# A change to a kernel

A Trainium2 kernel in Tile for eight cores. Each change is traced through the code before it is run; then its result is given, and at the end why.

## The inputs

From the reference program:

~~~python
D_MODEL = 1024
BATCH = 1
SEQ = 512
DEPTH = 2
DEC_BATCH = 1
DEC_SEQ = 256
PAST_LEN = 128
GRID_W = 64
CHUNK = 128
A_WIDTH = D_MODEL // 2
A_GROUPS = 4
A_GROUP_DIM = A_WIDTH // A_GROUPS
NA_HEADS = 8
NA_HEAD_DIM = (D_MODEL - A_WIDTH) // NA_HEADS
NA_WIDTH = NA_HEADS * NA_HEAD_DIM
NA_KH_MAX = 8
NA_KW = 16
DIFF_HEADS = 8
DIFF_HEAD_DIM = D_MODEL // DIFF_HEADS // 2
DIFF_WIDTH = DIFF_HEADS * 2 * DIFF_HEAD_DIM
D_FF = 4 * D_MODEL
Q_BLOCK = 128
LN_EPS = 1e-5
DEEPNORM_ALPHA = (2 * DEPTH) ** 0.25
DEEPNORM_BETA = (8 * DEPTH) ** -0.25
kernel_name = "hybrid_gmlp_natten_diffattn_encoder"
_first_inputs = setup_float32
_narrow_inputs = setup_float32
~~~

The reference program's inputs, by name, type and shape, before any split over the cores:

~~~text
x_prompt: bfloat16 [1, 512, 1024]
x_sample: bfloat16 [1, 256, 1024]
l0_w_in: bfloat16 [1024, 2560]
l0_w_out: bfloat16 [1024, 1024]
l0_gate_ln_g: bfloat16 [512]
l0_gate_ln_b: bfloat16 [512]
l0_w_spatial: bfloat16 [4, 128, 128]
l0_b_spatial: bfloat16 [4, 128]
l0_na_rpb: bfloat16 [8, 15, 31]
l0_ln1_g: bfloat16 [1024]
l0_ln1_b: bfloat16 [1024]
l0_w_ff1: bfloat16 [1024, 4096]
l0_w_ff2: bfloat16 [4096, 1024]
l0_ln2_g: bfloat16 [1024]
l0_ln2_b: bfloat16 [1024]
l1_w_in: bfloat16 [1024, 3072]
l1_w_out: bfloat16 [1024, 1024]
l1_lambda_q1: bfloat16 [64]
l1_lambda_k1: bfloat16 [64]
l1_lambda_q2: bfloat16 [64]
l1_lambda_k2: bfloat16 [64]
l1_subln_g: bfloat16 [128]
l1_ln1_g: bfloat16 [1024]
l1_ln1_b: bfloat16 [1024]
l1_w_ff1: bfloat16 [1024, 4096]
l1_w_ff2: bfloat16 [4096, 1024]
l1_ln2_g: bfloat16 [1024]
l1_ln2_b: bfloat16 [1024]
~~~

## The kernel

This version passes the check below. Parts that the changes do not touch are left out, as marked.

~~~python
import math
import ml_dtypes
import numpy as np
from concourse import bass, mybir
from concourse.kernels.custom_comms.operand import DstId, remote_transfer
from concourse.libnrt import PhysicalAddress, get_dma_mask_from_physical, logical_to_physical_core_id
BF = mybir.dt.bfloat16
F32 = mybir.dt.float32
ACT = mybir.ActivationFunctionType
ALU = mybir.AluOpType
AX = mybir.AxisListType
ALPHA = 4 ** 0.25
LAM_INIT = 0.8 - 0.6 * math.exp(-0.3)
EPS = 1e-5
BIG = 3.0e38
# ... lines 16 to 30 left out
def send(tc, cc, sem, peers):
    for arm in tc.SwitchCoreId([mybir.EngineType.Pool], n=256):
# ... lines 33 to 38 left out
        for rank, dst, src in todo:
# ... lines 40 to 45 left out
            transfers.append(
                remote_transfer(
                    dst_ids=[DstId(rid=pa.rid, pnc=pa.pnc)],
                    dma_engine_mask=lanes,
                    remote_sem=sem.sem,
                    src=src,
                    dst=dst,
# ... lines 53 to 60 left out
def kernel(tc, ins, outs):
    nc = tc.nc
    with tc.sbuf_pool(name="sb", bufs=1) as sb, tc.psum_pool(name="ps", bufs=1) as ps, tc.tile_pool(
# ... lines 64 to 77 left out
class Kernel:
    def __init__(self, tc, nc, sb, ps, dr, ins, outs):
        self.tc, self.nc, self.sb, self.ps, self.dr, self.ins, self.outs = tc, nc, sb, ps, dr, ins, outs
        self.pe, self.dve, self.act, self.pool, self.sp = nc.tensor, nc.vector, nc.scalar, nc.gpsimd, nc.sync
        self.bulk = []
    def T(self, shape, dt, name, tag=None, bufs=None):
        kw = {}
        if tag:
            kw["tag"] = tag
        if bufs:
            kw["bufs"] = bufs
        return self.sb.tile(shape, dt, name=name, **kw)
    def bank(self, shape, dt, name):
        return self.ps.tile(shape, dt, name=name, tag="bank", bufs=8)
# ... lines 92 to 100 left out
    def wout_chunks(self, l):
        w = self.T([128, 8, 1024], BF, f"wo{l}", tag="wo")
        src = self.ins[f"l{l}_w_out"]
# ... lines 104 to 116 left out
    def w1_chunks(self, l):
        w1, chunks = [], []
        for q in range(8):
            t = self.T([128, 8, 256], BF, f"w1_{l}_{q}", tag=f"w1_{q}")
            for h in range(2):
                src = self.ins[f"l{l}_w_ff1"][512 * h : 512 * h + 512, 256 * q : 256 * q + 256]
# ... lines 123 to 125 left out
    def w2_chunks(self, l):
        w2, chunks = [], []
        for q in range(4):
            t = self.T([128, 16, 256], BF, f"w2_{l}_{q}", tag=f"w2_{q}")
            for h in range(4):
                src = self.ins[f"l{l}_w_ff2"][512 * h : 512 * h + 512, 256 * q : 256 * q + 256]
# ... lines 132 to 134 left out
    def load_all(self, chunks, gate=None):
        for out, in_ in chunks:
            self.load_bulk(out, in_, gate)
            gate = None
    def warm(self, n):
        pt = self.bank([128, 128], F32, "warm")
        for _ in range(n):
            self.pe.matmul(pt[:], self.ones[:], self.ones[:], start=True, stop=True)
    def stats_mm(self, ysq, m0=0, m1=8, stat=None):
        if stat is None:
            stat = self.bank([128, 2, 48], F32, "op_stat")
        for m in range(m0, m1):
            self.pe.matmul(stat[:], self.ones[:], ysq[:, m], start=(m == 0), stop=(m == 7))
        return stat
    def layer_norm(self, ysq, stat, gain, bias, out):
        dve, act, T = self.dve, self.act, self.T
# ... lines 151 to 156 stand in the diff
        var = T([128, 48], F32, "ln_var", bufs=2)
        dve.scalar_tensor_tensor(var[:], stat[:, 1, :], EPS, m2[:], op0=ALU.add, op1=ALU.subtract)
        lnv = T([128, 48], F32, "ln_lnv", bufs=2)
        act.activation(lnv[:], var[:], ACT.Ln)
# ... lines 161 to 170 stand in the diff
        if m0 == 0:
            self.act.activation(ysq[:, sl, 1], ysq[:, sl, 0], ACT.Square)
        else:
            self.dve.tensor_tensor(ysq[:, sl, 1], ysq[:, sl, 0], ysq[:, sl, 0], op=ALU.mult)
    def spread(self, lnc, l):
        out = []
        for v in range(4):
            t = self.T([128, 8, 48], BF, f"ln_w{l}_{v}", tag=f"ln_w{v}")
            c = 32 * l + 8 * v
            self.pool.tensor_copy(t[:], lnc[:, c : c + 8].unsqueeze(2).to_broadcast([128, 8, 48]))
            out.append(t)
        return out
    def out_proj_ln(self, l, rc, wo, xres, cols):
        tc, cc, dve = self.tc, self.cc, self.dve
        def proj(h, m0, m1, pt=None):
            if pt is None:
                pt = self.bank([128, 4, 48], F32, "op_ps")
# ... lines 188 to 194 stand in the diff
            sl = slice(m0, m1)
            a = m0 % 4
            dve.scalar_tensor_tensor(
                ysq[h][:, sl, 0], xres[h][:, sl], ALPHA, pt[:, a : a + m1 - m0], op0=ALU.mult, op1=ALU.add
            )
            self.square(ysq[h], m0, m1)
        def norm(h, stat):
            xp = self.x1p[l][h]
            self.layer_norm(ysq[h], stat, cols[0], cols[1], xp[:, 0])
            s = self.sem()
# ... lines 205 to 227 stand in the diff
            xp = self.x1p[l][h]
            m = len(sides)
            pt = self.bank([128, n, m, 48], F32, "f1_ps")
            for k0 in (0, 4):
                for b in range(n):
                    bb = n * q + b
                    for k in range(k0, k0 + 4):
                        i = pe.matmul(
                            pt[:, b],
                            w1[bb // 2][:, k, 128 * (bb % 2) : 128 * (bb % 2) + 128],
                            xp[:, sides[0] : sides[0] + m, k, :],
                            start=(k == 0 and b == 0),
                            stop=(k == 7),
                            skip_group_check=True,
                        )
            return i, pt
        def act2(h, sides, q, n, pt):
            m = len(sides)
# ... lines 246 to 257 stand in the diff
            act2(1, (0, 1), q, 4, up(1, (0, 1), q, 4)[1])
        def down(q, side, h0, nh, late=16, pt=None, blocks=(0, 1, 2, 3)):
            fresh = pt is None
            if fresh:
                pt = self.bank([128, 4, nh, 48], F32, "f2_ps")
            for k0, k1 in ((0, late), (late, 16)):
                for b in blocks:
                    w = w2[2 * q + b // 2]
                    for k in range(k0, k1):
                        pe.matmul(
# ... lines 268 to 270 left out
                            start=(fresh and k == 0 and b == blocks[0]),
# ... lines 272 to 275 left out
        def partner(q):
# ... lines 277 to 282 left out
            cc.wait_inc(s, 16, acquire=[rcv[:]])
# ... lines 284 to 289 left out
        def total(h, m0, m1, pt, t):
            sl = slice(m0, m1)
            a = slice(m0 % 4, m0 % 4 + m1 - m0)
            dve.tensor_tensor(ysq[h][:, sl, 0], t[:, a], pt[:, a, 0, :], op=ALU.add)
            self.square(ysq[h], m0, m1)
        def norm(h, stat):
            self.layer_norm(ysq[h], stat, cols[2], cols[3], dst[h][:])
        if between:
            between()
        ysq = [T([128, 8, 2, 48], BF, "op_ysq", bufs=2) for h in range(2)]
        partner(0)
        partner(1)
        p0 = down(0, 0, 0, 1)
        total(0, 0, 4, p0, resid(0, 0))
        p1 = down(1, 0, 0, 1)
        t = [[None, resid(0, 1)], [resid(1, 0), resid(1, 1)]]
        total(0, 4, 8, p1, t[0][1])
# ... lines 307 to 342 stand in the diff
        self.pe.matmul(pS[:, 0:nk], lhsT, kT[:, c0 : c0 + nk], start=True, stop=True)
# ... lines 344 to 350 stand in the diff
        return z, nm
    def soft(self, znm, nk, tag, su):
        z, nm = znm
        P = self.T([128, 512], BF, "P" + tag, bufs=3)
        self.act.activation(P[:, 0:nk], z[:, 0:nk], ACT.Exp, scale=-1.0, bias=nm[:], accum_out=su)
        return P
    def run(self):
# ... lines 358 to 365 stand in the diff
        xv = [
            fin[j][:, 0:6, :].rearrange("p a b -> p (a b)").rearrange("p (h r k t) -> p h r k t", h=2, r=8, k=4) for j in range(2)
        ]
        def xT1(h, k):
            return xv[k // 4][:, h, :, k % 4, :]
        xn = []
        def load_x(i):
            t = T([128, 1024], BF, f"xn{i}", tag="xn", bufs=6)
            src = ins["x_prompt"][0, 128 * i : 128 * i + 128] if i < 4 else ins["x_sample"][0, 128 * (i - 4) : 128 * (i - 4) + 128]
            sp.dma_start(out=t[:], in_=src)
            xn.append(t)
        win0 = T([128, 8, 5, 64], BF, "win0", tag="h")
        self.ones = ones = T([128, 128], BF, "ones")
        dve.memset(ones[:], 1.0 / 1024.0)
        self.warm(22)
        load_x(0)
        ident_d = nc.inline_tensor(np.eye(128).astype(ml_dtypes.bfloat16), name="ident_c")
        self.ident = ident = T([128, 128], BF, "ident")
# ... lines 384 to 422 left out
        sp.dma_start(out=wsp[:], in_=ins["l0_w_spatial"][0])
        bsp = T([128, 1], BF, "bsp")
        sp.dma_start(out=bsp[:], in_=ins["l0_b_spatial"][0].unsqueeze(1))
        glg = T([128, 64], BF, "glg")
        sp.dma_start(out=glg[:], in_=ins["l0_gate_ln_g"][:].partition_broadcast(128))
        glb = T([128, 64], BF, "glb")
        sp.dma_start(out=glb[:], in_=ins["l0_gate_ln_b"][:].partition_broadcast(128))
        small = []
        lnr = T([64, 128], BF, "lnr")
        for l in range(2):
            for v, nm in enumerate(("ln1_g", "ln1_b", "ln2_g", "ln2_b")):
                n = 32 * l + 8 * v
                small.append((lnr[n : n + 8], ins[f"l{l}_{nm}"][:].rearrange("(m p) -> m p", p=128)))
        lamv = []
        for nm in ("q1", "k1", "q2", "k2"):
# ... lines 438 to 457 stand in the diff
            self.cc = cc
            self.sems = list(cc.sems)
            sem = self.sem
            xT = T([128, 8, 768], BF, "xT", tag="xT")
            vu = T([128, 6, 128], F32, "vu")
            V0 = T([128, 6, 64], BF, "V0")
            def flip(i):
                c = slice(128 * i, 128 * i + 128)
                for h in range(2):
                    pt = bank([128, 4, 128], BF, "xt_ps")
                    for k in range(4):
                        kk = 4 * h + k
                        pe.transpose(pt[:, k], xn[i][:, 128 * kk : 128 * kk + 128], ident[:])
                    if h == 0:
                        act.copy(xT[:, 0:4, c], pt[:])
                    else:
                        dve.tensor_copy(xT[:, 4:8, c], pt[:])
            def proj(p):
                pv = bank([128, 2, 192], F32, "v_ps")
                for i in range(2):
                    c = slice(256 * p + 128 * i, 256 * p + 128 * i + 128)
                    for k in range(8):
                        pe.matmul(pv[:, i], xT[:, k, c], win0[:, k, 0:3, :], start=(k == 0), stop=(k == 7))
                act.activation(vu[:, 2 * p : 2 * p + 2], pv[:, :, 0:128], ACT.Gelu_apprx_tanh)
                dve.tensor_copy(V0[:, 2 * p : 2 * p + 2], pv[:, :, 128:192])
# ... lines 483 to 507 left out
            def share_stats():
                sg_ = sem()
                n = cc.remote_dma_broadcast_einops(
                    st_all[:], st[:].rearrange("p a b -> p (a b)"), remote_sem=sg_, repeat="R p f -> S p R f"
                )
                cc.wait_inc(sg_, n, acquire=[st_all[:]])
# ... lines 514 to 516 left out
            proj(0)
            flip(2)
            flip(3)
            dve.tensor_tensor(wrev[:], wrev[:], mskt[:].unsqueeze(1).to_broadcast([128, 15, 64]), op=ALU.add)
            proj(1)
# ... lines 522 to 524 left out
            proj(2)
            act.preload_act_table_set("natural_log_exp_and_others")
            pq = qk(0, 512)
            gate_stats(4, 6)
            share_stats()
            rows = T([128, 1], F32, "g_rows")
# ... lines 531 to 543 stand in the diff
            def tile_of(i):
                seq = 0 if i < 4 else 1
                c0, nk, kt0 = (0, 512, 0) if seq == 0 else (512, 256, 4)
                return i - 4 * seq, c0, nk, kt0, nk // 128
            S, P, PT = {}, {}, {}
            def na_b(i):
                a, c0, nk, kt0, nb = tile_of(i)
                S[i] = bank([128, 512], F32, "s_ps")
                pe.matmul(S[i][:, 0:nk], revt[:], wrev[:, 7 - 2 * a : 7 - 2 * a + nk // 64], start=True, stop=False)
            def na_s(i):
                a, c0, nk, kt0, nb = tile_of(i)
                if i not in S:
                    na_b(i)
# ... lines 557 to 563 stand in the diff
                a, c0, nk, kt0, nb = tile_of(i)
                P[i] = self.soft(S[i], nk, "a", su0[:, i : i + 1])
            vl = T([128, 6, 64], BF, "g_vl")
            bsf = T([128, 1], F32, "bsf")
            up = T([128, 6, 64], F32, "g_up")
            ub = T([128, 6, 64], F32, "g_ub")
            def gate_pre():
                pool.tensor_copy(bsf[:], bsp[:])
                b2 = T([128, 64], F32, "g_b2")
                pool.tensor_scalar(b2[:], glb[:], rows[:], bsf[:], op0=ALU.mult, op1=ALU.add)
                u = vu[:, :, 64:128]
                pool.tensor_tensor(ub[:], u, b2[:].unsqueeze(1).to_broadcast([128, 6, 64]), op=ALU.mult)
                pool.tensor_tensor(up[:], u, glg[:].unsqueeze(1).to_broadcast([128, 6, 64]), op=ALU.mult)
            def gate_norm():
                tot = T([128, 12], F32, "tot")
                dve.tensor_reduce(tot[:], st_all[:].rearrange("p r f -> p f r"), axis=AX.X, op=ALU.add)
                mean = T([128, 6], F32, "g_mean")
# ... lines 581 to 597 left out
            def na_flip1(i):
                a, c0, nk, kt0, nb = tile_of(i)
                S[i] = pt = bank([128, 4, 128], BF, "pt_ps")
                for b in range(nb):
                    pe.transpose(pt[:, b], P[i][:, 128 * b : 128 * b + 128], ident[:])
            def na_flip2(i):
                a, c0, nk, kt0, nb = tile_of(i)
                PT[i] = T([128, 4, 128], BF, "PT", bufs=2)
                (dve.tensor_copy if i == 4 else act.copy)(PT[i][:, 0:nb], S[i][:, 0:nb])
            def na_out1(i):
                a, c0, nk, kt0, nb = tile_of(i)
                P[i] = po = bank([128, 64], F32, "o_ps")
                for b in range(nb):
                    pe.matmul(po[:], PT[i][:, b], V0[:, kt0 + b], start=(b == 0), stop=(b == nb - 1))
            def na_out2(i):
                rs = T([128, 1], F32, "rs", bufs=4)
                dve.reciprocal(rs[:], su0[:, i : i + 1])
                dve.tensor_scalar(mtok[:, i, 64:128], P[i][:], rs[:], None, op0=ALU.mult)
            wsT = T([128, 128], BF, "wsT")
            pwt = bank([128, 128], BF, "wst_ps")
            pe.transpose(pwt[:], wsp[:], ident[:])
# ... lines 619 to 621 left out
            act.copy(wsT[:], pwt[:])
            gate_norm()
            na_s(0)
            na_s(1)
            na_bias(0)
            pq = qk(512, 256)
            gate_pre()
# ... lines 629 to 669 stand in the diff
                for h in range(2):
                    src = ins["l1_w_in"][512 * h : 512 * h + 512, bass.ds(pid * 128 + 1024 * j, 128)]
                    win1_c.append((win1[:, 4 * h : 4 * h + 4, j, :], src.rearrange("(k p) c -> p k c", p=128)))
            dist = T([128, 896], F32, "dist", tag="scr")
            pool.iota(dist[:], pattern=[[1, 896]], base=-384, channel_multiplier=-1, allow_small_or_imprecise_dtypes=True)
            q1 = T([128, 768], BF, "q1", tag="q0")
            x2 = [T([128, 8, 48], BF, f"x2_{h}") for h in range(2)]
            def gather(h, j):
                s = sem()
                n = cc.remote_dma_broadcast_einops(
                    xv[j][:, h].rearrange("p r k t -> p r (k t)"),
                    x2[h][:, 4 * j : 4 * j + 4].rearrange("p k t -> p (k t)"),
                    remote_sem=s,
                    repeat="R p f -> S p R f",
                )
                cc.wait_inc(s, n, acquire=[xv[j][:, h]])
            W = {}
            def started0(i):
                self.load_all(w2_0c[6:] + win1_c, i)
            def between0():
                W["w1"], c = self.w1_chunks(1)
                self.load_all(c[:4])
# ... lines 692 to 699 stand in the diff
                for j in range(2):
                    prod = T([128, 64], F32, f"lprod{j}")
                    ls = T([128, 1], F32, f"ls{j}")
                    dve.tensor_tensor(prod[:], lamv[2 * j][:], lamv[2 * j + 1][:], op=ALU.mult)
                    dve.tensor_reduce(ls[:], prod[:], axis=AX.X, op=ALU.add)
                    le = T([128, 1], F32, f"le{j}")
                    act.activation(le[:], ls[:], ACT.Exp)
# ... lines 707 to 735 stand in the diff
            for k in range(8):
                for j in range(3):
                    last = qkv(pts[j], j, 0, (k,))
                if k == 5:
# ... lines 740 to 858 stand in the diff
                for m in range(4):
                    pe.transpose(pt[:, m], xo[h][:, 4 * j + m], ident[:])
                f = fin[j]
                (act.copy if j or h == 0 else dve.tensor_copy)(f[row : row + 48, 0], pt[:])
                s = sem()
                send(tc, cc, s, lambda me: [] if me == 0 else [(0, f[row : row + 48, me], f[row : row + 48, 0])])
                for arm in tc.SwitchCoreId([mybir.EngineType.Pool], n=256):
                    if arm.logical % 8 == 0:
                        cc.wait_inc(s, total, acquire=[f[row : row + 48, 1:8]])
                c = slice(512 * j, 512 * j + 512)
# ... lines 869 to 872 stand in the diff
~~~

## The check

Each version is built for the chip and then run in the instruction-level simulator with its race detector on. The run must end, and the outputs must be finite and agree with the reference within bounds. A version can fail by a data race, a semaphore race, a deadlock, NaN or inf, wrong values, a read of memory that it has not written, or a refusal by the build. The simulator fills memory that was never written with NaN and refuses most reads of bytes that still belong to an earlier tile. Tile gives a tile its slot at its first write; tiles of one tag take their slots in the order in which the code first writes them, while other ready work may be reordered; a deadlock over slots is found when the kernel is built.

## Change 1, to the kernel above

~~~diff
--- before.py
+++ after.py
@@ -151,6 +151,8 @@
         mean = stat[:, 0, :]
         m2 = T([128, 48], F32, "ln_m2", bufs=2)
         act.activation(m2[:], mean, ACT.Square)
+        mb = T([128, 48], BF, "ln_mb", bufs=2)
+        act.copy(mb[:], mean)
         d = T([128, 8, 48], BF, "ln_d", bufs=2)
         sl = [slice(0, 4), slice(4, 8)]
         wide = lambda a: a.unsqueeze(1).to_broadcast([128, 4, 48])
@@ -161,10 +163,11 @@
         rstd = T([128, 48], BF, "ln_rstd", bufs=2)
         act.activation(rstd[:], lnv[:], ACT.Exp, scale=-0.5)
         for j in sl:
-            dve.tensor_tensor(d[:, j], ysq[:, j, 0], wide(mean), op=ALU.subtract)
+            dve.tensor_tensor(d[:, j], ysq[:, j, 0], wide(mb[:]), op=ALU.subtract)
+        for j in sl:
+            dve.tensor_tensor(d[:, j], d[:, j], gain[:, j], op=ALU.mult)
         for j in sl:
             dve.tensor_tensor(d[:, j], d[:, j], wide(rstd[:]), op=ALU.mult)
-            dve.tensor_tensor(d[:, j], d[:, j], gain[:, j], op=ALU.mult)
             dve.tensor_tensor(out[:, j], d[:, j], bias[:, j], op=ALU.add)
     def square(self, ysq, m0, m1):
         sl = slice(m0, m1)
@@ -188,7 +191,7 @@
             for m in range(m0, m1):
                 for r in range(8):
                     self.pe.matmul(
-                        pt[:, m % 4], wo[:, r, 128 * m : 128 * m + 128], rc[:, r, 48 * h : 48 * h + 48], start=(r == 0), stop=(r == 7)
+                        pt[:, m % 4], wo[:, r, 128 * m : 128 * m + 128], rc[h][:, r], start=(r == 0), stop=(r == 7)
                     )
             return pt
         def evac(h, m0, m1, pt):
@@ -205,23 +208,15 @@
             send(tc, cc, s, lambda me: [(me ^ 1, xp[:, 1], xp[:, 0])])
             cc.wait_inc(s, 16, acquire=[xp[:, 1]])
         ysq = [self.T([128, 8, 2, 48], BF, "op_ysq", bufs=2) for h in range(2)]
-        evac(0, 0, 4, proj(0, 0, 4))
-        evac(0, 4, 6, proj(0, 4, 6))
-        stat = self.stats_mm(ysq[0], 0, 4)
-        evac(0, 6, 8, proj(0, 6, 8))
-        self.stats_mm(ysq[0], 4, 6, stat)
-        p = proj(1, 0, 3)
-        self.stats_mm(ysq[0], 6, 8, stat)
-        proj(1, 3, 4, p)
-        p1 = proj(1, 4, 8)
-        norm(0, stat)
-        self.warm(14)
-        def second():
-            evac(1, 0, 4, p)
-            evac(1, 4, 8, p1)
-            norm(1, self.stats_mm(ysq[1]))
-        return second
-    def ffn(self, l, w1, w2, cols, dst, second, each, late, started=None, between=None):
+        state = {}
+        def project(h, m0):
+            state[m0] = proj(h, m0, m0 + 4)
+        def keep(h, m0):
+            evac(h, m0, m0 + 4, state[m0])
+        def close(h):
+            norm(h, self.stats_mm(ysq[h]))
+        return project, keep, close
+    def ffn(self, l, w1, w2, cols, dst, op, each, late, started=None, between=None):
         tc, cc, pe, act, dve, T = self.tc, self.cc, self.pe, self.act, self.dve, self.T
         hid = T([128, 16, 2, 2, 48], BF, f"h{l}", tag="h")
         def up(h, sides, q, n):
@@ -246,12 +241,17 @@
             r = T([128, n, m, 48], F32, "f1_r", bufs=3)
             act.activation(r[:], pt[:], ACT.Relu)
             dve.tensor_tensor(hid[:, n * q : n * q + n, sides[0] : sides[0] + m, h, :], r[:], r[:], op=ALU.mult)
+        project, keep, close = op
         i, pt = up(0, (0,), 0, 8)
-        second()
+        for m in (0, 4):
+            project(1, m)
+            keep(1, m)
         if started:
             started(i)
+        pt1 = up(0, (0,), 1, 8)[1]
+        close(1)
         act2(0, (0,), 0, 8, pt)
-        act2(0, (0,), 1, 8, up(0, (0,), 1, 8)[1])
+        act2(0, (0,), 1, 8, pt1)
         for q in range(2):
             act2(0, (1,), q, 8, up(0, (1,), q, 8)[1])
         for q in range(4):
@@ -307,36 +307,28 @@
         p0 = down(0, 0, 1, 1, blocks=(0, 1))
         stat = self.stats_mm(ysq[0])
         down(0, 0, 1, 1, pt=p0, blocks=(2, 3))
-        p1 = down(1, 0, 1, 1, blocks=(0, 1))
-        p2 = down(1, 0, 1, 1, blocks=(2, 3))
+        p1 = down(1, 0, 1, 1)
         norm(0, stat)
         if not late:
             each(0)
         total(1, 0, 4, p0, t[1][0])
-        total(1, 4, 6, p1, t[1][1])
-        stat = self.stats_mm(ysq[1], 0, 6)
-        total(1, 6, 8, p2, t[1][1])
-        self.stats_mm(ysq[1], 6, 8, stat)
+        total(1, 4, 8, p1, t[1][1])
         if late:
             each(0)
-        norm(1, stat)
+        norm(1, self.stats_mm(ysq[1]))
         each(1)
-    def turn(self, src_tok, seq):
-        if seq == 0:
-            self.mT = self.T([128, 8, 2, 48], BF, "mT", bufs=2)
-        n, t0, f0, f = ((4, 0, 0, 32), (2, 4, 32, 16))[seq]
-        pt = self.bank([128, n, 128], BF, "mt_ps")
-        for i in range(n):
-            self.pe.transpose(pt[:, i], src_tok[:, t0 + i], self.ident[:])
-        src = pt[:].rearrange("p i x -> p (i x)").rearrange("p (s h f) -> p s h f", s=8, h=2)
-        eng = self.act.copy if seq == 0 else self.dve.tensor_copy
-        return eng(self.mT[:, :, :, f0 : f0 + f], src)
-    def to_owner(self, rc):
+    def turn(self, src_tok, h):
+        mT = self.T([128, 8, 48], BF, "mT", bufs=4)
+        pt = self.bank([128, 3, 128], BF, "mt_ps")
+        for j, i in enumerate((2 * h, 2 * h + 1, 4 + h)):
+            self.pe.transpose(pt[:, j], src_tok[:, i], self.ident[:])
+        own = lambda a: a.rearrange("p i x -> p (i x)").rearrange("p (s f) -> p s f", s=8)
+        self.act.copy(mT[:, :, 0:32], own(pt[:, 0:2]))
+        return mT, self.dve.tensor_copy(mT[:, :, 32:48], own(pt[:, 2:3]))
+    def to_owner(self, rc, mT):
         cc = self.cc
         s = self.sem()
-        n = cc.remote_dma_broadcast_einops(
-            rc[:], self.mT[:].rearrange("p s h f -> p s (h f)"), remote_sem=s, rearrange="R p S f -> S p R f"
-        )
+        n = cc.remote_dma_broadcast_einops(rc[:], mT[:], remote_sem=s, rearrange="R p S f -> S p R f")
         cc.wait_inc(s, n, acquire=[rc[:]])
     def scores(self, lhsT, kT, c0, nk):
         pS = self.bank([128, 512], F32, "s_ps")
@@ -344,7 +336,7 @@
         return pS
     def biased(self, pS, nk, table):
         z = self.T([128, 512], F32, "z", tag="xn", bufs=6)
-        nm = self.T([128, 1], F32, "nm", bufs=8)
+        nm = self.T([128, 1], F32, "nm", bufs=16)
         self.dve.tensor_tensor_reduce(
             z[:, 0:nk], pS[:, 0:nk], table, scale=1.0, scalar=BIG, op0=ALU.add, op1=ALU.min, accum_out=nm[:]
         )
@@ -358,8 +350,7 @@
         tc, nc, ins, outs, T, bank = self.tc, self.nc, self.ins, self.outs, self.T, self.bank
         pe, dve, act, pool, sp = self.pe, self.dve, self.act, self.pool, self.sp
         st_all = T([128, 8, 12], F32, "st_all")
-        rc0 = T([128, 8, 96], BF, "rc0")
-        rc1 = T([128, 8, 96], BF, "rc1")
+        rc = [[T([128, 8, 48], BF, f"rc{l}_{h}") for h in range(2)] for l in range(2)]
         self.x1p = x1p = [[T([128, 2, 8, 48], BF, f"x1p{l}_{h}") for h in range(2)] for l in range(2)]
         self.prt = prt = [[T([128, 4, 2, 48], BF, f"prt{l}_{q}") for q in range(2)] for l in range(2)]
         fin = [T([128, 8, 512], BF, f"fin{j}") for j in range(2)]
@@ -438,20 +429,22 @@
             t = T([128, 64], BF, f"lam{nm}")
             small.append((t[:], ins[f"l1_lambda_{nm}"][:].partition_broadcast(128)))
             lamv.append(t)
-        sg = T([128, 128], BF, "sg")
-        small.append((sg[:], ins["l1_subln_g"][:].partition_broadcast(128)))
+        sg = T([128, 1], BF, "sg")
+        small.append((sg[:], ins["l1_subln_g"][:].unsqueeze(1)))
         slope_d = nc.inline_tensor(np.array([[2.0 ** -(h + 1)] for h in range(8)], np.float32), name="slope_c")
         slope = T([128, 1], F32, "slope")
         small.append((slope[:], slope_d[bass.ds(pid, 1), :].broadcast_to([128, 1])))
         epst = T([128, 1], F32, "epst")
         pool.memset(epst[:], EPS)
+        eps40 = T([128, 1], F32, "eps40")
+        pool.memset(eps40[:], EPS * 2.0 ** -40)
         b40 = T([128, 1], F32, "b40")
         pool.memset(b40[:], -20.0 * math.log(2.0))
         q0 = T([128, 768], BF, "q0", tag="q0")
         k0 = T([128, 768], BF, "k0", tag="k0")
         cm = tc.collective(
             replica_groups=GROUP,
-            shared_outs=[st_all[:], rc0[:], rc1[:]] + [t[:] for t in fin] + [t[:] for l in prt for t in l] + [t[:] for l in x1p for t in l],
+            shared_outs=[st_all[:]] + [t[:] for l in rc for t in l] + [t[:] for t in fin] + [t[:] for l in prt for t in l] + [t[:] for l in x1p for t in l],
             sems=28,
         )
         with cm as cc:
@@ -531,13 +524,12 @@
             dve.tensor_reduce(rows[:], wsp[:], axis=AX.X, op=ALU.add)
             wo0, wo0_c = self.wout_chunks(0)
             w1_0, w1_0c = self.w1_chunks(0)
-            for c in wo0_c + w1_0c[:6]:
+            for n, c in enumerate(wo0_c + w1_0c[:5]):
                 self.load_bulk(*c)
-                if small:
+                for _ in range(2 if n == 0 else 1):
                     sp.dma_start(out=small[0][0], in_=small[0][1])
                     small.pop(0)
             assert not small
-            self.load_all(w1_0c[6:8])
             w2_0, w2_0c = self.w2_chunks(0)
             mtok = T([128, 6, 128], BF, "mtok", tag="mtok")
             su0 = T([128, 6], F32, "su0")
@@ -557,7 +549,7 @@
                 pe.matmul(S[i][:, 0:nk], q0[0:64, 128 * i : 128 * i + 128], k0[0:64, c0 : c0 + nk], start=False, stop=True)
             def na_bias(i):
                 a, c0, nk, kt0, nb = tile_of(i)
-                nm = T([128, 1], F32, "nm", bufs=8)
+                nm = T([128, 1], F32, "nm", bufs=16)
                 dve.tensor_reduce(nm[:], S[i][:, 0:nk], axis=AX.X, op=ALU.min)
                 S[i] = S[i], nm
             def na_soft(i):
@@ -629,41 +621,46 @@
             xown = T([128, 2, 8, 48], BF, "xown")
             pidp = pool.partition_id()
             for h in range(2):
-                pool.tensor_copy(xown[:, h, :, 0:32], xT[:, :, bass.ds(pidp * 64 + 32 * h, 32)])
-                pool.tensor_copy(xown[:, h, :, 32:48], xT[:, :, bass.ds(pidp * 32 + (512 + 16 * h), 16)])
+                pool.tensor_copy(xown[:, h, :, 0:32], xT[:, :, bass.ds(pidp * 32 + 256 * h, 32)])
+                pool.tensor_copy(xown[:, h, :, 32:48], xT[:, :, bass.ds(pidp * 16 + (512 + 128 * h), 16)])
+            order = (0, 1, 4, 2, 3, 5)
+            def at(f, t):
+                if 0 <= t < 6:
+                    f(order[t])
             for t in range(8):
-                if t + 2 < 6:
-                    na_s(t + 2)
-                if 0 <= t - 1 < 6:
-                    na_flip1(t - 1)
-                if 0 <= t - 2:
-                    na_out1(t - 2)
-                if t + 1 < 6:
-                    na_bias(t + 1)
-                if t < 6:
-                    na_soft(t)
+                if t:
+                    at(na_s, t + 2)
+                at(na_flip1, t - 1)
+                at(na_out1, t - 2)
+                at(na_bias, t + 1)
+                at(na_soft, t)
                 if t == 0:
                     qk_copy(512, 256, pq)
-                if 0 <= t - 1 < 6:
-                    na_flip2(t - 1)
-                if 0 <= t - 2:
-                    na_out2(t - 2)
+                    na_s(4)
+                at(na_flip2, t - 1)
+                at(na_out2, t - 2)
                 if t == 3:
                     gate_mix()
+                    plc = bank([128, 64], BF, "lnc_ps")
+                    pe.transpose(plc[:], lnr[:], ident[0:64, 0:64])
+                    lnc = T([128, 64], BF, "lnc")
+                    act.copy(lnc[:], plc[:])
+                if t == 4:
+                    mT, last = self.turn(mtok, 0)
+                    self.to_owner(rc[0][0], mT)
+                    self.load_all(w1_0c[5:8], last)
+                    cols0 = self.spread(lnc, 0)
                 if t >= 4:
                     self.warm(3)
-                if t == 7:
-                    self.turn(mtok, 0)
-            last = self.turn(mtok, 1)
-            self.to_owner(rc0)
+            mT, last = self.turn(mtok, 1)
+            self.to_owner(rc[0][1], mT)
             self.load_all(w1_0c[8:] + w2_0c[:6], last)
-            plc = bank([128, 64], BF, "lnc_ps")
-            pe.transpose(plc[:], lnr[:], ident[0:64, 0:64])
-            lnc = T([128, 64], BF, "lnc")
-            act.copy(lnc[:], plc[:])
-            cols0 = self.spread(lnc, 0)
+            op0 = project, keep, close = self.out_proj_ln(0, rc[0], wo0, [xown[:, h] for h in range(2)], cols0)
+            for m in (0, 4):
+                project(0, m)
+                keep(0, m)
+            close(0)
             self.warm(14)
-            second = self.out_proj_ln(0, rc0, wo0, [xown[:, h] for h in range(2)], cols0)
             win1 = T([128, 8, 3, 128], BF, "win1", tag="xT")
             win1_c = []
             for j in range(3):
@@ -692,8 +689,8 @@
                 W["rest"] = c[4:]
                 constants()
             def constants():
-                sgf = T([128, 128], F32, "sgf")
-                pool.tensor_scalar(sgf[:], sg[:], 1.0 - LAM_INIT, None, op0=ALU.mult)
+                sgc = T([128, 1], F32, "sgc")
+                pool.tensor_scalar(sgc[:], sg[:], 1.0 - LAM_INIT, None, op0=ALU.mult)
                 W["alibi"] = alibi = T([128, 896], F32, "alibi", tag="tab")
                 act.activation(alibi[:], dist[:], ACT.Abs, scale=slope[:])
                 e = []
@@ -707,29 +704,26 @@
                     e.append(le)
                 nlam = T([128, 1], F32, "nlam")
                 dve.scalar_tensor_tensor(nlam[:], e[1][:], -LAM_INIT, e[0][:], op0=ALU.add, op1=ALU.subtract)
-                lident = T([128, 128], F32, "lident")
-                pool.tensor_scalar(lident[:], ident[:], nlam[:], None, op0=ALU.mult)
-                W["sgf"], W["nlam"], W["lident"] = sgf, nlam, lident
-            self.ffn(0, w1_0, w2_0, cols0, x2, second, lambda h: [gather(h, j) for j in range(2)], False, started=started0, between=between0)
-            w1_1, alibi, sgf, nlam, lident = W["w1"], W["alibi"], W["sgf"], W["nlam"], W["lident"]
+                W["sgc"], W["nlam"] = sgc, nlam
+            self.ffn(0, w1_0, w2_0, cols0, x2, op0, lambda h: [gather(h, j) for j in range(2)], False, started=started0, between=between0)
+            w1_1, alibi, sgc, nlam = W["w1"], W["alibi"], W["sgc"], W["nlam"]
             k1 = T([128, 768], BF, "k1", tag="k0")
             vT1 = T([128, 768], BF, "vT1", tag="PTv")
             V1 = T([128, 6, 128], BF, "V1")
-            pieces = ((0, 512, 0), (512, 256, 32))
+            pieces = ((0, 256, 0, 32), (512, 128, 32, 16))
             def nat(t, h, c0, n):
-                return t[:, c0 : c0 + n].rearrange("p (r h t) -> p r h t", r=8, h=2)[:, :, h, :]
+                return t[:, c0 + n * h : c0 + n * h + n].rearrange("p (r t) -> p r t", r=8)
             def qkv(pt, j, h, ks):
                 for k in ks:
                     i = pe.matmul(pt[:], win1[:, k, j], xT1(h, k), start=(k == 0), stop=(k == 7))
                 return i
             def qk_out(h, pq, pk):
-                for c0, n, f0 in pieces:
-                    f = n // 16
+                for c0, n, f0, f in pieces:
                     act.activation(nat(q1, h, c0, n), pq[:, :, f0 : f0 + f], ACT.Copy, scale=-0.125)
                     dve.tensor_copy(nat(k1, h, c0, n), pk[:, :, f0 : f0 + f])
             def v_out(h, pv):
-                for c0, n, f0 in pieces:
-                    act.copy(nat(vT1, h, c0, n), pv[:, :, f0 : f0 + n // 16])
+                for c0, n, f0, f in pieces:
+                    act.copy(nat(vT1, h, c0, n), pv[:, :, f0 : f0 + f])
             w2_1, w2_1c = self.w2_chunks(1)
             wo1, wo1_c = self.wout_chunks(1)
             pts = [bank([128, 8, 48], F32, f"{n}1_ps") for n in "qkv"]
@@ -740,119 +734,147 @@
                     self.load_all(W["rest"] + wo1_c + w2_1c[:1], last)
             qk_out(0, pts[0], pts[1])
             v_out(0, pts[2])
-            pts = [bank([128, 8, 48], F32, f"{n}1_ps") for n in "qkv"]
-            for k in range(8):
-                for j in range(2):
-                    qkv(pts[j], j, 1, (k,))
-            qk_out(1, pts[0], pts[1])
-            qkv(pts[2], 2, 1, range(4))
+            su1 = T([128, 2, 6], F32, "su1")
+            S, Z, P, PT, D = {}, {}, {}, {}, {}
+            def da_s(i, lo, hi):
+                a, c0, nk, kt0, nb = tile_of(i)
+                w = hi - lo
+                if w > 256:
+                    pts = [bank([128, 512], F32, "s_ps")[:, 0:w] for n in range(2)]
+                else:
+                    pt = bank([128, 2, 256], F32, "s_ps")
+                    pts = [pt[:, n, 0:w] for n in range(2)]
+                for n in range(2):
+                    r = slice(64 * n, 64 * n + 64)
+                    pe.matmul(pts[n], q1[r, 128 * i : 128 * i + 128], k1[r, c0 + lo : c0 + hi], start=True, stop=True)
+                S[i] = pts
+            def da_z(i, lo, hi):
+                a = tile_of(i)[0]
+                tab = alibi[:, 384 - 128 * a + lo : 384 - 128 * a + hi]
+                new = i not in Z
+                if new:
+                    Z[i] = [(T([128, 512], F32, "z", tag="xn", bufs=6), BIG) for n in range(2)]
+                for n in range(2):
+                    z, init = Z[i][n]
+                    nm = T([128, 1], F32, "nm", bufs=16)
+                    dve.tensor_tensor_reduce(
+                        z[:, lo:hi], S[i][n], tab, scale=1.0, scalar=init if new else init[:], op0=ALU.add, op1=ALU.min, accum_out=nm[:]
+                    )
+                    Z[i][n] = z, nm
+            def da_soft(i, n):
+                nk = tile_of(i)[2]
+                P[i, n] = self.soft(Z[i][n], nk, "ab"[n], su1[:, n, i : i + 1])
+            def da_mix(i):
+                r = T([128, 2], F32, "recip", bufs=4)
+                dve.reciprocal(r[:], su1[:, :, i])
+                D[i] = T([128, 2, 128], BF, "D", bufs=3)
+                dve.tensor_scalar(D[i][:, 0], ident[:], r[:, 0:1], None, op0=ALU.mult)
+                dve.tensor_scalar(D[i][:, 1], ident[:], r[:, 1:2], nlam[:], op0=ALU.mult, op1=ALU.mult)
+            def da_flip1(i):
+                nb = tile_of(i)[4]
+                S[i] = pt = bank([128, 4, 128], F32, "dpt_ps")
+                for b in range(nb):
+                    for n in range(2):
+                        pe.matmul(pt[:, b], P[i, n][:, 128 * b : 128 * b + 128], D[i][:, n], start=(n == 0), stop=(n == 1))
+            def da_flip2(i):
+                nb = tile_of(i)[4]
+                PT[i] = T([128, 4, 128], BF, "PT", bufs=2)
+                dve.tensor_copy(PT[i][:, 0:nb], S[i][:, 0:nb])
+            O = {}
+            def da_out(i, h, j):
+                kt0, nb = tile_of(i)[3:]
+                if j == 0:
+                    O[h] = bank([128, 384], F32, "do_ps")
+                for b in range(nb):
+                    pe.matmul(O[h][:, 128 * j : 128 * j + 128], V1[:, kt0 + b], PT[i][:, b], start=(b == 0), stop=(b == nb - 1))
+            M, Q = {}, {}
+            def rms_sq(h, c0, c1):
+                if c0 == 0:
+                    Q[h] = T([128, 384], BF, "rms_sq", bufs=2), bank([128, 384], F32, "rms_ps")
+                sq, ps = Q[h]
+                act.activation(sq[:, c0:c1], O[h][:, c0:c1], ACT.Square)
+                pe.matmul(ps[:, c0:c1], ones[:], sq[:, c0:c1], start=True, stop=True)
+            def rms_norm(h, c0, c1):
+                if c0 == 0:
+                    M[h] = T([128, 8, 48], BF, "mT", bufs=4), T([128, 384], F32, "rms_r", bufs=2)
+                mT, rr = M[h]
+                act.activation(rr[:, c0:c1], Q[h][1][:, c0:c1], ACT.Ln, scale=2.0 ** -37, bias=eps40[:])
+                act.activation(rr[:, c0:c1], rr[:, c0:c1], ACT.Exp, scale=-0.5, bias=b40[:])
+                for a, b, f0, f in ((0, 256, 0, 32), (256, 384, 32, 16)):
+                    if c0 <= a and b <= c1:
+                        own = lambda t: t[:, a:b].rearrange("p (s f) -> p s f", s=8)
+                        i = dve.scalar_tensor_tensor(mT[:, :, f0 : f0 + f], own(O[h]), sgc[:], own(rr), op0=ALU.mult, op1=ALU.mult)
+                return i
             def turn_v():
                 vt = bank([128, 6, 128], BF, "vt_ps")
                 for b in range(6):
                     pe.transpose(vt[:, b], vT1[:, 128 * b : 128 * b + 128], ident[:])
                 dve.tensor_copy(V1[:], vt[:])
-            dtok = T([128, 6, 128], BF, "dtok", tag="mtok")
-            su1 = T([128, 2, 6], F32, "su1")
-            ssq = T([128, 6], F32, "ssq")
-            S, P, PT, O = {}, {}, {}, {}
-            def da_s(i):
-                a, c0, nk, kt0, nb = tile_of(i)
-                S[i] = [self.scores(q1[64 * n : 64 * n + 64, 128 * i : 128 * i + 128], k1[64 * n : 64 * n + 64], c0, nk) for n in range(2)]
-            def da_bias(i):
-                a, c0, nk, kt0, nb = tile_of(i)
-                tab = alibi[:, 384 - 128 * a : 384 - 128 * a + nk]
-                S[i] = [self.biased(S[i][n], nk, tab) for n in range(2)]
-            def da_soft(i):
-                a, c0, nk, kt0, nb = tile_of(i)
-                P[i] = [self.soft(S[i][n], nk, "ab"[n], su1[:, n, i : i + 1]) for n in range(2)]
-            D, R = {}, {}
-            epsu = T([128, 6], F32, "epsu")
-            def da_mix(i):
-                D[i] = T([128, 128], BF, "D", bufs=3)
-                r = T([128, 1], F32, "recip", bufs=4)
-                dve.reciprocal(r[:], su1[:, 1, i : i + 1])
-                if i < 4:
-                    ratio = T([128, 1], F32, "ratio", bufs=4)
-                    pool.tensor_scalar(ratio[:], su1[:, 0, i : i + 1], r[:], nlam[:], op0=ALU.mult, op1=ALU.mult)
-                    pool.tensor_scalar(D[i][:], ident[:], ratio[:], None, op0=ALU.mult)
-                else:
-                    dve.tensor_scalar(D[i][:], lident[:], su1[:, 0, i : i + 1], r[:], op0=ALU.mult, op1=ALU.mult)
-                pool.tensor_scalar(epsu[:, i : i + 1], su1[:, 0, i : i + 1], su1[:, 0, i : i + 1], EPS * 2.0 ** -40, op0=ALU.mult, op1=ALU.mult)
-            def da_flip1(i):
-                a, c0, nk, kt0, nb = tile_of(i)
-                S[i] = pt = bank([128, 4, 128], F32, "dpt_ps")
-                for b in range(nb):
-                    pe.matmul(pt[:, b], P[i][0][:, 128 * b : 128 * b + 128], ident[:], start=True, stop=False)
-                    pe.matmul(pt[:, b], P[i][1][:, 128 * b : 128 * b + 128], D[i][:], start=False, stop=True)
-            def da_flip2(i):
-                a, c0, nk, kt0, nb = tile_of(i)
-                PT[i] = T([128, 4, 128], BF, "PT", bufs=2)
-                (act.copy if i in (1, 3) else dve.tensor_copy)(PT[i][:, 0:nb], S[i][:, 0:nb])
-            def da_out1(i):
-                a, c0, nk, kt0, nb = tile_of(i)
-                O[i] = po = bank([128, 128], F32, "do_ps")
-                for b in range(nb):
-                    pe.matmul(po[:], PT[i][:, b], V1[:, kt0 + b], start=(b == 0), stop=(b == nb - 1))
-            def da_sq(i):
-                junk = T([128, 128], BF, "junk", bufs=1)
-                act.activation(junk[:], O[i][:], ACT.Square, accum_out=ssq[:, i : i + 1])
-            def da_rms(a, b):
-                n = b - a
-                ar = T([128, 4], F32, "ar", bufs=2)
-                dve.scalar_tensor_tensor(ar[:, 0:n], ssq[:, a:b], 2.0 ** -47, epsu[:, a:b], op0=ALU.mult, op1=ALU.add)
-                lr = T([128, 4], F32, "lr", bufs=2)
-                act.activation(lr[:, 0:n], ar[:, 0:n], ACT.Ln)
-                rr = T([128, 4], F32, "rr", bufs=2)
-                act.activation(rr[:, 0:n], lr[:, 0:n], ACT.Exp, scale=-0.5, bias=b40[:])
-                for i in range(n):
-                    D[a + i] = rr[:, i : i + 1]
-            def da_norm(i):
-                dve.scalar_tensor_tensor(dtok[:, i], O[i][:], D[i], sgf[:], op0=ALU.mult, op1=ALU.mult)
-            da_s(0)
+            def span(t, early=False):
+                nk = tile_of(order[t])[2]
+                return (0, nk // 2) if early else (nk // 2, nk) if t < 3 else (0, nk)
+            pts = [bank([128, 8, 48], F32, f"{n}1_ps") for n in "qkv"]
+            for k in range(4):
+                for j in range(2):
+                    qkv(pts[j], j, 1, (k,))
+            for t in range(2):
+                da_s(order[t], *span(t, True))
+                da_z(order[t], *span(t, True))
+            for k in range(4, 8):
+                for j in range(2):
+                    qkv(pts[j], j, 1, (k,))
+            da_s(order[2], *span(2, True))
+            da_z(order[2], *span(2, True))
+            qk_out(1, pts[0], pts[1])
+            qkv(pts[2], 2, 1, range(4))
+            cols1 = self.spread(lnc, 1)
+            da_s(order[0], *span(0))
             qkv(pts[2], 2, 1, range(4, 8))
-            da_s(1)
-            da_bias(0)
-            for t in range(9):
-                if 0 <= t - 1 < 6:
-                    da_mix(t - 1)
-                if 0 <= t - 3 < 6:
-                    da_out1(t - 3)
+            da_s(order[1], *span(1))
+            da_z(order[0], *span(0))
+            op1 = project, keep, close = self.out_proj_ln(1, rc[1], wo1, x2, cols1)
+            for t in range(7):
+                if t:
+                    da_mix(order[t - 1])
                 if t + 2 < 6:
-                    da_s(t + 2)
-                if 0 <= t - 1 < 6:
-                    da_flip1(t - 1)
+                    da_s(order[t + 2], *span(t + 2))
+                if t:
+                    da_flip1(order[t - 1])
+                if t == 5:
+                    last = rms_norm(0, 0, 384)
+                    self.to_owner(rc[1][0], M[0][0])
+                    self.load_all(w2_1c[1:4], last)
                 if t + 1 < 6:
-                    da_bias(t + 1)
+                    da_z(order[t + 1], *span(t + 1))
                 if t < 6:
-                    da_soft(t)
+                    da_soft(order[t], 0)
+                    da_soft(order[t], 1)
                 if t == 0:
                     v_out(1, pts[2])
                     turn_v()
-                if 0 <= t - 2 < 6:
-                    da_flip2(t - 2)
-                for i in {4: (0,), 5: (1,), 6: (2, 3), 7: (4,), 8: (5,)}.get(t, ()):
-                    da_sq(i)
-                if t == 7:
-                    da_rms(0, 4)
-                    self.warm(4)
-                if t == 8:
-                    da_norm(0)
-                    da_norm(1)
-                    da_rms(4, 6)
-                    for i in range(2, 6):
-                        da_norm(i)
-                    self.warm(8)
-                    self.turn(dtok, 0)
-            last = self.turn(dtok, 1)
-            self.to_owner(rc1)
-            self.load_all(w2_1c[1:], last)
-            self.warm(24)
-            cols1 = self.spread(lnc, 1)
-            second = self.out_proj_ln(1, rc1, wo1, x2, cols1)
+                if t == 6:
+                    project(0, 0)
+                if t:
+                    da_flip2(order[t - 1])
+                    da_out(order[t - 1], (t - 1) // 3, (t - 1) % 3)
+                if t == 4:
+                    rms_sq(0, 0, 384)
+                if t == 6:
+                    rms_sq(1, 0, 256)
+                    keep(0, 0)
+                    project(0, 4)
+                    rms_sq(1, 256, 384)
+                    rms_norm(1, 0, 256)
+                    last = rms_norm(1, 256, 384)
+                    keep(0, 4)
+            self.to_owner(rc[1][1], M[1][0])
+            self.load_all(w2_1c[4:], last)
+            close(0)
+            self.warm(14)
             xo = [T([128, 8, 48], BF, f"xo{h}") for h in range(2)]
             total = sum(min(16, lanes_of(me, 0)) for me in range(1, 8))
-            y0 = outs[0][0].rearrange("(c h t) f -> t c h f", h=2, t=32)
-            y1 = outs[1][0].rearrange("(c h t) f -> t c h f", h=2, t=16)
+            y0 = outs[0][0].rearrange("(h c t) f -> t c h f", h=2, t=32)
+            y1 = outs[1][0].rearrange("(h c t) f -> t c h f", h=2, t=16)
             def finish(h, j):
                 row = 64 * h
                 pt = bank([48, 4, 128], BF, "fin_ps")
@@ -869,4 +891,4 @@
                 with tc.If(pid == 0):
                     sp.dma_start(out=y0[:, :, h, c], in_=f[row : row + 32])
                     sp.dma_start(out=y1[:, :, h, c], in_=f[row + 32 : row + 48])
-            self.ffn(1, w1_1, w2_1, cols1, xo, second, lambda h: [finish(h, j) for j in range(2)], True)
+            self.ffn(1, w1_1, w2_1, cols1, xo, op1, lambda h: [finish(h, j) for j in range(2)], True)
~~~

### Trace

1. Hunks in order.
   - layer_norm: new tile `mb` (tag ln_mb), and the gain multiply moves ahead of rstd.
   - out_proj_ln: reads `rc[h][:, r]` and returns `project, keep, close`.
   - ffn: takes `op`, emits the second half's projection between two `up` calls, and `down(1, 0, 1, 1)` is no longer split.
   - turn/to_owner: one half per call, `mT` bufs=4, bank `mt_ps` [128,3,128].
   - `nm` gets bufs=16. The `rc` buffers become four of [128,8,48]. `sg` is [128,1]; `eps40` is new.
   - Small loads: two pops on the first trip. Token ownership and `order` change.
   - Layer-1 attention: `da_s` works in key spans and puts both heads' scores in one bank when w <= 256. `da_z` chains its minima, and `D` carries both reciprocals. `O[h]` is feature-major, with the RMS taken through a `ones` matmul.
   - Output views: `(h c t)`.

2. layer_norm. `act.copy(mb[:], mean)` reads PSUM on ACT, which is legal, and writes mb before the DVE subtract. (y-mean)*gain*rstd+bias is the same product reordered. It closes on algebra; bf16 rounding of the mean is small.

3. Projection. `state[m0]` is keyed only by m0. In layer 0 the order is project(0,0), keep(0,0), project(0,4), keep(0,4), then h=1. In layer 1 it is project(0,0), keep(0,0), project(0,4), keep(0,4), then h=1 in ffn. Each entry is consumed before it is overwritten. `close(h)` runs after both keeps of that h.

4. ffn banks. `pt` (f1_ps), two op_ps, `pt1` and the stat bank make at most five of eight, and `act2(0, (0,), 0, 8, pt)` then `pt1` release them. No slot cycle appears.

5. turn. For h=0, tiles 0, 1, 4 give 3·128 columns; `own(pt[:, 0:2])` splits 256 into s=8, f=32, so owner s gets tokens 32s. `xown` reads `pidp * 32 + 256 * h`, which agrees. Seq 1: 128 columns into s=8, f=16, against `pidp * 16 + (512 + 128 * h)`, which agrees. `y0` as `(h c t)` puts token 256h+32c+t back in place. The last trip, h=1, uses tiles 2, 3, 5.

6. Layer-0 order (0,1,4,2,3,5). At t=0, `na_s(4)` comes after `qk_copy(512, 256, pq)`, so q0 is written; `na_bias` at t=0 takes tile 1, already scored. At t=1, na_s takes order[3]=2 and na_bias takes tile 4. At t=4, `na_out2(order[2])` precedes `self.turn(mtok, 0)`, and gate_mix ran at t=3. At t=7, order[5] finishes before the last turn. Closed.

7. Small loads: 8 ln + 4 lambda + sg + slope = 14. Pops number len(wo0_c)+5+1. The old loop needed len(wo0_c)+6 >= 14; the new one needs exactly 14, so len(wo0_c) must be 8. That length is in left-out lines; 8 fits both versions.

8. Semaphores: share_stats 1, to_owner 4, norm sends 4, partner 4, gather 4, finish 4 make 21, under `sems=28`.

9. Early scores. Is q1/k1 written for the read? `qk_out(0, ...)` writes q1, k1 columns 0:256 and 512:640. Early tile 0 reads q columns 0:128 and keys 0:256; tile 1 reads q columns 128:256; tile 4 reads q columns 512:640 and keys 512:640. All written.

10. `da_z` bookkeeping. Tile 0: first span scalar BIG, second span `init[:]` from the first nm. z slots: three early tiles take six of tag xn; order[3] first writes at t=2, after da_soft(order[0]) at t=0 released two. nm has 16 slots for far fewer live values. Closed.

11. RMS. ones is 1/1024, so ps = mean/8; 2^-37·ps = 2^-40·mean, plus EPS·2^-40; the Exp adds -20 ln2 and yields 1/sqrt(mean+EPS). `nlam` = e1 - LAM_INIT - e0 = -lambda, applied in `D[:, 1]`. Values close. In `rms_norm` only `O[h]` is PSUM, so one PSUM input is used.

12. Banks late in layer 1. At t=2: scores of tiles 2 and 3 (four banks), dpt_ps, O[0]: six. At t=6: dpt_ps, O[1], Q[1], two op_ps: within eight.

13. PSUM groups. O[h]'s j=1 group starts with start=True after j=0 has stopped, so the cleared bits belong to finished sums. The same holds for each block of dpt_ps.

14. The shared score bank. For span (0,256): `pt = bank([128, 2, 256], F32, "s_ps")` is 2·256·4 = 2048 bytes, one whole bank. n=0: `q1[0:64]`, `k1[0:64]` write `pt[:, 0, 0:256]`. n=1: `q1[64:128]`, `k1[64:128]` write `pt[:, 1, 0:256]`. The contraction is 64 rows starting at partition 0, then at partition 64, so the two matmuls occupy different row tiles, and both write all 128 partitions of one bank. Does anything order them? Both are on TensorE and adjacent, with no other instruction between. The Trainium skill's TensorE page says matmuls at distinct row groups run concurrently, a few ns apart. Its PSUM page says different row tiles may not access the same bank at the same time, that software must synchronise them, and that two such writes raise a collision or give silently wrong sums. In-order start and end of matmuls does not separate 256-column streams.

15. Does Tile add a wait? Two TensorE instructions on one bank get queue order only, which does not suffice across row tiles; distinct PSUM tiles would cure it. The removed `da_s` called `self.scores` once per n, each with its own `bank([128, 512], ...)`; the new w > 256 branch also takes two banks. Only the w <= 256 branch shares.

16. How often: tiles 0 and 1 use w=256 twice each, tile 4 w=128 twice, tile 5 w=256 once: seven pairs on every core, the first right after the k<4 qkv matmuls. Disjoint columns do not help, since the conflict goes by bank and quadrant.

17. Elsewhere for the same pattern: na_s reads `q0[0:64]` from partition 0 only; the rows of `revt` are in left-out lines. No other printed new code mixes row starts in one bank.

18. Weighing. Indices, values, slots and semaphores close on the printed lines. The one open place is step 14: adjacent, unordered row-tile writes into one bank, present on every schedule. The forecast is a PSUM bank conflict reported as a race, first met at tile 0's early scores. The remaining doubt is whether the simulator's detector models row-tile concurrency.

Verdict before the run: it fails with a data race (chance of passing: 30 in 100).

### Result

The version failed with a data race.

~~~text
concourse.bass_interp.WorkerRaceCondition: Worker process crashed during simulation: 2 (exit code 1), 4 (exit code 1), 5 (exit code 1), 6 (exit code 1), 7 (exit code 1), 8 (exit code 1)
Worker 2 raised bass_rust.PsumBankConflict: PSUM bank conflict (core 1): PE WRITE(s_ps_2935) and the earlier PE WRITE(s_ps_2935) both use PSUM bank 6, partitions 0-31, and nothing orders them: the earlier instruction is PE instruction #2412 and engine PE is only synchronized with PE instructions through #2392. PSUM collision: two Tensor Engine matmuls from different row tiles (stationary operands at SBUF partitions 0 and 64, tiling mode 64x128) write the same PSUM bank quadrant (partitions 0-127 and 0-127) without ordering. The PE array runs different row tiles of one tiling mode concurrently; [cut]
Prior Instruction I-2936 :  PE Matmult wait:S[DVE_88]>=115 out=[dt.float32@s_ps_2935_set:[[512, 128], [1, 256]]] in=[dt.bfloat16@k1_2861_set:[[768, 64], [1, 256]], dt.bfloat16@q1_1047_set:[[768, 64], [1, 128]]] start_tensor_calc=True stop_tensor_calc=True tile_size=(64, 128) tile_position=(0, 0) ldweights=False  layer=timed_kernel
Current Instruction I-2937 :  PE Matmult out=[dt.float32@s_ps_2935_set+256:[[512, 128], [1, 256]]] in=[dt.bfloat16@k1_2861_set+49152:[[768, 64], [1, 256]], dt.bfloat16@q1_1047_set+49152:[[768, 64], [1, 128]]] start_tensor_calc=True stop_tensor_calc=True tile_size=(64, 128) tile_position=(64, 0) ldweights=False  update:S[PE_88]+=10 layer=timed_kernel
Prior Instruction Traceback:
File "kernel.py", line 66, in kernel
body(tc, nc, sb, ps, dr, ins, outs)
File "kernel.py", line 70, in body
Kernel(tc, nc, sb, ps, dr, ins, outs).run()
File "kernel.py", line 821, in run
da_s(order[t], *span(t, True))
~~~

## Trying a fix

Step 14 found this fault. The message's I-2936 and I-2937 are its n=0 and n=1 matmuls, row tiles (0, 0) and (64, 0), writing s_ps_2935 in bank 6; its end is cut. The repair gives each n its own bank at every width.

~~~diff
--- before.py
+++ after.py
@@ -740,9 +740,5 @@
                 a, c0, nk, kt0, nb = tile_of(i)
                 w = hi - lo
-                if w > 256:
-                    pts = [bank([128, 512], F32, "s_ps")[:, 0:w] for n in range(2)]
-                else:
-                    pt = bank([128, 2, 256], F32, "s_ps")
-                    pts = [pt[:, n, 0:w] for n in range(2)]
+                pts = [bank([128, 512], F32, "s_ps")[:, 0:w] for n in range(2)]
                 for n in range(2):
                     r = slice(64 * n, 64 * n + 64)
~~~

Two live PSUM tiles never share a bank, so all seven narrow pairs separate. The new risk is slots: the q and k banks plus three early pairs make eight, and the v bank then waits for a pair whose da_z is already emitted; no cycle follows. The loop peaks near seven or eight. Values and indices stay the same. The remaining doubt is a fault later in layer 1, where the simulator has not yet been. Chance of passing: 82 in 100.

The patched version passed the check.

The pass confirms that separate banks at every width cure the fault, and that no second fault lay behind it in the simulator; the patched version was not run on a chip. The patch adds no ordering between the two matmuls of a pair. It gives up only the packing of each narrow pair into one bank, so seven pairs on each core take two banks instead of one. The early key spans and the rest of the change stay. No other printed line shows the same slip.

## Why change 1 failed

The deciding rule stands on the TensorE and PSUM pages of the Trainium skill: different row tiles of one tiling mode run concurrently, and two of them may not write one bank quadrant unordered. Before the change, each `self.scores` call in `da_s` took its own bank.

The hazard is real on the chip too: the PSUM page measured error 1004 for such writes at four or more columns per matmul, and the reported pair has 256. This kernel was not run on one.

The trace in hindsight. The forecast was right. Step 14 decided it, and step 15 added that queue order is no protection. Step 11 is false in "only `O[h]` is PSUM": the `ACT.Ln` there reads `Q[h][1]`, also a bank. The DVE instruction itself does have one PSUM input. Step 1's "both heads' scores" is loose: by `DIFF_HEADS = 8` and the slope picked by `pid`, each core holds one head, and `n` counts its two score maps. The seven pairs of step 16 recount correctly. Step 18's doubt about the detector is settled: it models row-tile concurrency. Step 7's chunk count of 8 rested on left-out lines; the patched version's pass shows that it holds.

To carry over. When a change packs the outputs of several matmuls into one PSUM bank, compare the start partitions of their stationary operands: matmuls from different row tiles of one tiling mode that write the same 32-partition quadrant of it need separate banks or explicit ordering, and disjoint columns do not suffice.
